# A change to a kernel

A Trainium2 kernel in Tile. Each change is traced through the code before it is run; then its result is given, and at the end why.

## The inputs

From the reference program:

~~~python
D_MODEL = 1024
BATCH = 1
SEQ = 1024
DEPTH = 1
DEC_BATCH = 8
DEC_SEQ = 4
PAST_LEN = 8192
PAGE_SIZE = 128
D_MIX = D_MODEL
D_CONV = D_MIX // 2
CONV_HEADS = 8
D_POOL = D_MIX - D_CONV
POOL_WINDOWS = (2, 4, 8, 16)
N_POOL_GROUPS = len(POOL_WINDOWS)
POOL_GC = D_POOL // N_POOL_GROUPS
POOL_MAX = max(POOL_WINDOWS)
CONV_W = 3
D_IN = 4 * D_CONV + 2 * D_POOL
EPS = 1e-6
kernel_name = "hymba_conv_pool_decoder_step"
_drawn_inputs = setup_inputs
def setup_inputs(seed: int = 0) -> dict:
    key = jax.random.key(seed)
    ks = jax.random.split(key, 12)
    f32 = jnp.float32
    x_prompt = jax.random.normal(ks[0], (BATCH, SEQ, D_MODEL), f32)
    x_sample = jax.random.normal(ks[1], (DEC_BATCH, DEC_SEQ, D_MODEL), f32)
    state_conv = jax.random.normal(ks[2], (DEPTH, DEC_BATCH, CONV_W - 1, D_CONV), f32)
    state_pool = jax.random.normal(ks[3], (DEPTH, DEC_BATCH, POOL_MAX - 1, D_POOL), f32)
    norm_g = 1.0 + 0.02 * jax.random.normal(ks[4], (DEPTH, D_MODEL), f32)
    w_in = jax.random.normal(ks[5], (DEPTH, D_MODEL, D_IN), f32) * D_MODEL ** -0.5
    conv_w = jax.random.normal(ks[6], (DEPTH, CONV_W, D_CONV), f32) * CONV_W ** -0.5
    pool_w = jax.random.normal(ks[7], (DEPTH, N_POOL_GROUPS, POOL_GC, POOL_GC), f32) * POOL_GC ** -0.5
    pool_scale = 1.0 + 0.02 * jax.random.normal(ks[8], (DEPTH, D_POOL), f32)
    w_out = jax.random.normal(ks[9], (DEPTH, D_MIX, D_MODEL), f32) * D_MIX ** -0.5
    final_g = 1.0 + 0.02 * jax.random.normal(ks[10], (D_MODEL,), f32)
    return {"x_prompt": x_prompt, "x_sample": x_sample,
            "state_conv": state_conv, "state_pool": state_pool,
            "norm_g": norm_g, "w_in": w_in, "conv_w": conv_w, "pool_w": pool_w,
            "pool_scale": pool_scale, "w_out": w_out, "final_g": final_g}
def setup_inputs(seed=0):
    import zlib
    import numpy as np
    out = dict(_drawn_inputs(seed))
    spreads = {}
    factors = {}
    for name, (base, spread) in spreads.items():
        noise = np.random.default_rng([zlib.crc32(name.encode()), seed]).standard_normal(out[name].shape)
        drawn = base * np.exp(spread * noise) if base else spread * noise
        out[name] = __import__('jax').numpy.asarray(drawn.astype(out[name].dtype))
    for name, factor in factors.items():
        out[name] = (out[name] * factor).astype(out[name].dtype)
    return out
~~~

## The kernel

This version passes the check below.

~~~python
from contextlib import ExitStack
import concourse.bass as bass
import concourse.tile as tile
from concourse import mybir
from concourse._compat import with_exitstack
F32 = mybir.dt.float32
F32R = mybir.dt.float32r
AF = mybir.ActivationFunctionType
ALU = mybir.AluOpType
ET = mybir.EngineType
P = 128
D = 1024
KD = D // P
KH = KD // 2
SEQ = 1024
NB, NS = 8, 4
NSAMP = NB * NS
TOK = SEQ + NSAMP
NT = 3
TN = TOK // NT
NG = 4
NJ = 4
TAPS = 3
PM = 16
NWARM = 10
EPS = 1e-6
PAIRS = [(("v", 0), ("zb", 0)), (("c", 0), ("u", 0)), (("za", 0), ("b", 0)),
         (("v", 3), ("zb", 3)), (("c", 1), ("u", 1)), (("za", 1), ("b", 1)),
         (("v", 2), ("zb", 2)), (("c", 2), ("u", 2)), (("za", 2), ("b", 2)),
         (("v", 1), ("zb", 1)), (("c", 3), ("u", 3)), (("za", 3), ("b", 3))]
NP = len(PAIRS)
M_ORDER = [t for pair in PAIRS for t in pair]
NF = 2
M_BASE = {"b": 0, "c": 512, "u": 1024, "za": 1536, "v": 2048, "zb": 2560}
E_ORDER = [0, 4, 7, 1, 6, 2, 5, 3]
WF = NF * P + 1
NTT = 5
T0 = NTT * P
TC = TOK - T0
NTOK = (TOK + P - 1) // P
C_CW = 0
C_PS = C_CW + TAPS * NJ
C_CNT = C_PS + NG
C_FG = C_CNT + PM
C_ALL = C_FG + KD
@with_exitstack
def trunk(ctx, tc, xt, xres, xct, w_first, w_in, w_out, pool_w, par, fg, sconv, spool,
          yt, yc_out, nconv_p, npool_p, nconv_s, npool_s):
    nc = tc.nc
    cst = ctx.enter_context(tc.tile_pool(name="cst", bufs=1))
    xp = ctx.enter_context(tc.tile_pool(name="xp", bufs=1))
    wp = ctx.enter_context(tc.tile_pool(name="wp", bufs=1))
    tp = ctx.enter_context(tc.tile_pool(name="tp", bufs=9))
    sp = ctx.enter_context(tc.tile_pool(name="sp", bufs=3))
    sm = ctx.enter_context(tc.tile_pool(name="sm", bufs=2))
    ps = ctx.enter_context(tc.tile_pool(name="ps", bufs=8, space=bass.MemoryType.PSUM))
    cols = [slice(n * TN, (n + 1) * TN) for n in range(NT)]
    both = slice(0, 2 * TN)
    MUL, ADD, SUB = ALU.mult, ALU.add, ALU.subtract
    n0, n1, n2 = cols
    vt = nc.vector.tensor_tensor
    def tmp(name, dtype=F32):
        return tp.tile([P, TOK], dtype, tag="tmp", name=name)
    def snap(name):
        return sp.tile([P, TN], F32, tag="snap", name=name)
    def bank(name):
        return ps.tile([P, 512], F32, tag="ps", name=name)
    def xtile(tag, name):
        return xp.tile([P, 2, KH, TN], F32R, tag=tag, name=name)
    wz = nc.const_aps.tensor(1.0, [P, 512], mybir.dt.bfloat16)
    pw = bank("warm")
    for _ in range(NWARM):
        nc.tensor.matmul(pw, wz[:, 0:P], wz, start=True, stop=True)
    raw = {2: xp.tile([P, KD, TN], F32, tag="xa", name="raw_2"),
           1: xp.tile([P, KD, TN], F32, tag="xc", name="raw_1"),
           0: xp.tile([P, KD, TN], F32, tag="xd", name="raw_0")}
    wfraw = wp.tile([P, KD, WF], F32, tag="wraw", name="wfraw")
    def load_x(n, k, m):
        nc.sync.dma_start(raw[n][:, k:k + m, :], xt[:, n * KD + k:n * KD + k + m, :])
    GROUPS = ((0, 1), (1, 2), (3, 2), (5, 3))
    for k, m in GROUPS:
        nc.sync.dma_start(wfraw[:, k:k + m, :], w_first[:, k:k + m, :])
        for n in (2, 0):
            load_x(n, k, m)
    for k in (0, 4):
        load_x(1, k, 4)
    wraw = {}
    def load_w(p):
        t = wp.tile([P, 4, KH * P], F32, tag="wraw", name=f"wraw_{p}")
        nc.sync.dma_start(t, w_in[:, 2 * p - 2:2 * p].rearrange("p t (h k) c -> p (t h) (k c)", h=2))
        wraw[p] = t
    eps = cst.tile([P, 1], F32, name="eps")
    nc.vector.memset(eps, EPS)
    warm = cst.tile([P, 1], F32, name="warm")
    nc.scalar.activation(warm[:, 0:1], eps, AF.Sqrt)
    ones = tmp("ones")[:, :P]
    nc.vector.memset(ones, 1.0)
    one = cst.tile([P, 1], F32, name="one")
    nc.vector.memset(one, 1.0)
    onesr = cst.tile([P, P], F32R, name="onesr")
    nc.vector.tensor_copy(onesr, ones)
    ident = sm.tile([P, 19 * NB], F32, tag="swin", name="ident")[:, :P]
    nc.gpsimd.memset(ident, 0.0)
    nc.gpsimd.affine_select(out=ident, in_=ident, compare_op=ALU.not_equal, fill=1.0, base=0,
                            pattern=[[-1, P]], channel_multiplier=1)
    ss = cst.tile([P, NTOK], F32, name="ss")
    nc.vector.memset(ss, 1.0)
    part = cst.tile([P, C_ALL], F32, name="part")
    scb = cst.tile([P, NJ, 6 * NB], F32, name="scb")
    spb = cst.tile([P, NG, 19 * NB], F32, name="spb")
    vb = cst.tile([P, PM + TOK], F32, name="vb")
    nc.vector.memset(vb[:, 0:PM], 0.0)
    up = cst.tile([P, 2 + TOK], F32, name="up")
    nc.vector.memset(up[:, 0:2], 0.0)
    ncp = cst.tile([P, NJ, 2], F32, name="ncp")
    npp = cst.tile([P, NG, PM - 1], F32, name="npp")
    R = cst.tile([P, TOK], F32, name="R")
    R2 = cst.tile([P, TOK], F32, name="R2")
    gain = cst.tile([P, KD], F32, name="gain")
    def split2(hi, lo, src):
        nc.scalar.activation(hi, src, AF.Copy)
        nc.vector.tensor_tensor(lo, src, hi.bitcast(F32), op=ALU.subtract)
    def split(dst, src):
        split2(dst[:, 0], dst[:, 1], src)
    A11, A12, A22 = xtile("xe", "A11"), xtile("xf", "A12"), xtile("xg", "A22")
    A21 = xtile("xb", "A21")
    pl = [xtile("xh", "pl_0"), xtile("xi", "pl_1")]
    blocks = {(0, 0): A11, (0, 1): A12, (1, 0): A21, (1, 1): A22, (2, 0): pl[0], (2, 1): pl[1]}
    def split_x(n, k, g):
        dst, src = blocks[n, k // KH], raw[n][:, k]
        hi, lo = (dst[:, a, k % KH] for a in range(2))
        nc.scalar.activation(hi, src, AF.Copy, scale=g)
        nc.vector.scalar_tensor_tensor(lo, src, g, hi.bitcast(F32), op0=MUL, op1=SUB)
    def wtile(i, shape, name, dtype=F32R):
        return wp.tile(shape, dtype, tag=f"wt{i}", name=name)
    w0 = [wtile(h, [P, 2, KH, 2 * P], f"w0_{h}") for h in range(2)]
    def prep_w0(k0, m):
        for h in range(2):
            a, b = max(k0, h * KH), min(k0 + m, (h + 1) * KH)
            if a < b:
                q = slice(a - h * KH, b - h * KH)
                split2(w0[h][:, 0, q], w0[h][:, 1, q], wfraw[:, a:b, :2 * P])
    pm = {}
    def project_first(n, k):
        if k == 0:
            for i in range(2):
                pm[i, n] = bank(f"pm_{i}_{n}")[:, :TN]
        for s, (a, b) in enumerate(((0, 0), (1, 0), (0, 1))):
            for i in range(2):
                nc.tensor.matmul(pm[i, n], w0[k // KH][:, a, k % KH, i * P:(i + 1) * P],
                                 blocks[n, k // KH][:, b, k % KH],
                                 start=k == 0 and s == 0, stop=k == KD - 1 and s == 2)
    unit = {}
    slot = {}
    tw = {}
    def make_t(p, steps=(0, 1)):
        w = wraw[p]
        if 0 in steps:
            tw[p] = wp.tile([P, 4, KH * P], F32, tag="tw", name=f"tw_{p}")
        t = tw[p]
        if 0 in steps:
            vt(t[:, 0:2], w[:, 2:4], w[:, 0::2], op=SUB)
        if 1 in steps:
            vt(t[:, 2], w[:, 3], t[:, 0], op=SUB)
            vt(t[:, 3], w[:, 1], t[:, 2], op=SUB)
    def make_unit(p, u):
        if p not in slot:
            q = slot[p - 1]
            slot[p] = {"a": q["spare"], "d": q["a"], "c": q["c"], "b": q["d"], "spare": q["b"]}
        t = wtile(slot[p][u], [P, 2, 2, KH * P], f"w{u}_{p}")
        src = {"a": wraw, "b": wraw, "c": tw, "d": tw}[u][p][:, 0:2 if u in "ac" else 4][:, -2:]
        split(t, src)
        unit[p, u] = t
    WHERE = {"B21": ("a", 1), "B11": ("a", 0), "B12": ("b", 0), "B22": ("b", 1),
             "T1": ("c", 0), "T3": ("c", 1), "T2": ("d", 0), "T4": ("d", 1)}
    def block(pt, p, w, x, first, last):
        u, i = WHERE[w]
        t = unit[p, u]
        seq = [(k, a, b) for k in range(KH) for a, b in ((0, 1), (1, 0))]
        seq += [(k, 0, 0) for k in range(KH)]
        for s, (k, a, b) in enumerate(seq):
            nc.tensor.matmul(pt, t[:, a, i, k * P:(k + 1) * P], x[:, b, k],
                             start=first and s == 0, stop=last and s == len(seq) - 1,
                             skip_group_check=True)
    def load_rows(t, xk):
        nc.sync.dma_start(xk, xres[t * P:(t + 1) * P])
        return xk
    def square_rows(t, xk):
        nc.scalar.activation(xk, xk, AF.Square, accum_out=ss[:, t:t + 1])
    REST = 2 * TN - T0
    def squares_head(acc):
        sh = tmp("sq_h")[:, :KD * REST].rearrange("p (k c) -> p k c", k=KD)
        nc.scalar.activation(sh, raw[1][:, :, TN - REST:], AF.Square)
        return sh
    def sums_head(acc, sh):
        vt(sh[:, :4], sh[:, :4], sh[:, 4:], op=ADD)
        vt(sh[:, :2], sh[:, :2], sh[:, 2:4], op=ADD)
        vt(acc[:, :REST], sh[:, 0], sh[:, 1], op=ADD)
    def squares_last():
        sq = []
        for k in range(0, KD, 3):
            t = tmp(f"sq_{k}").rearrange("p (k c) -> p k c", c=TN)[:, :min(3, KD - k)]
            nc.scalar.activation(t, raw[2][:, k:min(k + 3, KD)], AF.Square)
            sq.append(t)
        return sq
    def sums_last(acc, sq):
        out = acc[:, REST:TC]
        vt(sq[0], sq[0], sq[1], op=ADD)
        vt(sq[0][:, :2], sq[0][:, :2], sq[2], op=ADD)
        yield
        vt(out, sq[0][:, 0], sq[0][:, 1], op=ADD)
        vt(out, out, sq[0][:, 2], op=ADD)
    def sums_rest(acc):
        pt = bank("rest")
        for t in range(NTT, NTOK):
            m = min(P, TOK - t * P)
            i = t - NTT
            nc.tensor.matmul(pt[:m, i:i + 1], acc[:, i * P:i * P + m], one, start=True, stop=True)
        nc.scalar.copy(ss[:, NTT:NTOK - 1], pt[:, :NTOK - 1 - NTT])
        nc.scalar.copy(ss[:NSAMP, NTOK - 1:], pt[:NSAMP, NTOK - 1 - NTT:NTOK - NTT])
    def rows():
        mru = sm.tile([P, 3, NTOK], F32, tag="mru", bufs=1, name="mru")
        ms, r, u = mru[:, 0], mru[:, 1], mru[:, 2]
        nc.vector.tensor_scalar(ms, ss, 1.0 / D, EPS, op0=ALU.mult, op1=ALU.add)
        nc.scalar.activation(u, ms, AF.Sqrt)
        nc.vector.reciprocal(r, u)
        nc.vector.tensor_tensor(u, ms, r, op=ALU.mult)
        nc.vector.tensor_tensor(u, u, r, op=ALU.mult)
        nc.vector.tensor_scalar(u, u, -0.5, 1.5, op0=ALU.mult, op1=ALU.add)
        nc.vector.tensor_tensor(r, r, u, op=ALU.mult)
        rh = sm.tile([P, NTOK], F32R, tag="rh", bufs=1, name="rh")
        nc.scalar.activation(rh, r, AF.Copy)
        vt(u, r, rh.bitcast(F32), op=ALU.subtract)
        dh, dl = (tp.tile([P, TOK], F32R, tag="tmp", name=f"diag_{a}") for a in range(2))
        for t in range(NTOK):
            m = min(P, TOK - t * P)
            nc.scalar.activation(dh[:, t * P:t * P + m], ident[:, :m], AF.Copy, scale=rh[:, t:t + 1].bitcast(F32))
            nc.vector.tensor_scalar(dl[:, t * P:t * P + m], ident[:, :m], u[:, t:t + 1], None, op0=ALU.mult)
        return dh, dl
    def rows_out(diag):
        for n in range(NT):
            pt = bank(f"pr_{n}")[:, :TN]
            for a in (1, 0):
                nc.tensor.matmul(pt, onesr, diag[a][:, cols[n]], start=a == 1, stop=a == 0)
            nc.scalar.copy(R[:, cols[n]], pt)
        nc.scalar.activation(R2, R, AF.Square)
    def sums_row(sums, name):
        w = sums.shape[1]
        pt = bank(f"pr_{name}")[:, :w]
        two = [tp.tile([P, TOK], F32R, tag="tmp", name=f"two_{a}_{name}")[:, :w] for a in range(2)]
        split2(two[0], two[1], sums)
        for a in (1, 0):
            nc.tensor.matmul(pt, onesr, two[a], start=a == 1, stop=a == 0)
        return pt
    def rows_rsqrt(out, pt, name):
        t = tp.tile([P, 512], F32, tag="tmp", name=f"rt_{name}")[:, :pt.shape[1]]
        nc.scalar.activation(t, pt, AF.Sqrt, scale=1.0 / D, bias=eps[:, 0:1])
        nc.vector.reciprocal(out, t)
        nc.vector.scalar_tensor_tensor(t, pt, D * EPS, out, op0=ALU.add, op1=ALU.mult)
        nc.vector.tensor_tensor(t, t, out, op=ALU.mult)
        nc.vector.tensor_scalar(t, t, -0.5 / D, 1.5, op0=ALU.mult, op1=ALU.add)
        nc.vector.tensor_tensor(out, out, t, op=ALU.mult)
    def silu(z):
        nc.scalar.activation(z, z, AF.Silu)
    done = []
    spill = []
    def finish_mix(m, name):
        done.append(m)
        if len(done) < KD:
            d = tc.dram_tile([P, TOK], F32, name=f"spill_{name}")
            nc.sync.dma_start(d, m)
            spill.append(d)
    pooled = {}
    szb = {}
    pws = cst.tile([P, 2, NG, P], F32R, name="pws")
    def after_v(g):
        w = 2 << g
        nc.scalar.copy(spb[:, g, 15 * NB:], vb[:, PM + SEQ:])
        nc.scalar.copy(npp[:, g, :], vb[:, PM + SEQ - 15:PM + SEQ])
        a, sa = vb, spb[:, g, :]
        bufs = [tmp(f"win_{g}_{z}") for z in range(min(g + 1, 2))]
        sbufs = [sm.tile([P, 19 * NB], F32, tag="swin", name=f"swin_{g}_{z}") for z in range(min(g + 1, 2))]
        st = 0
        for l in range(g + 1):
            s = 1 << l
            lo2 = 2 * s
            o, so = bufs[l % 2], sbufs[l % 2]
            nc.vector.tensor_tensor(o[:, lo2:PM + SEQ], a[:, lo2:PM + SEQ], a[:, lo2 - s:PM + SEQ - s], op=ALU.add)
            st += s
            nc.vector.tensor_tensor(so[:, st * NB:], sa[:, st * NB:], sa[:, (st - s) * NB:(19 - s) * NB], op=ALU.add)
            a, sa = o, so
        pt = tmp(f"pl_{g}")
        nc.vector.scalar_tensor_tensor(pt[:, 0:SEQ], a[:, PM:PM + SEQ], 1.0 / w, vb[:, PM:PM + SEQ],
                                       op0=ALU.mult, op1=ALU.subtract)
        nc.vector.scalar_tensor_tensor(pt[:, SEQ:], sa[:, 15 * NB:], 1.0 / w, spb[:, g, 15 * NB:],
                                       op0=ALU.mult, op1=ALU.subtract)
        e = w - 1
        ft = sm.tile([P, PM], F32, tag="first", bufs=1, name=f"first_{g}")
        nc.vector.tensor_tensor(ft[:, :e], a[:, PM:PM + e], part[:, C_CNT:C_CNT + e], op=ALU.mult)
        nc.vector.tensor_tensor(pt[:, 0:e], ft[:, :e], vb[:, PM:PM + e], op=ALU.subtract)
        two = [tmp(f"pooled_{g}_{a}", F32R) for a in range(2)]
        split2(two[0], two[1], pt)
        pooled[g] = two
    def pool_linear(g):
        m = tmp(f"yb_{g}")
        for n in range(NT):
            pt = bank(f"pp_{g}_{n}")
            for s, (a, b) in enumerate(((0, 1), (1, 0), (0, 0))):
                nc.tensor.matmul(pt[:, :TN], pws[:, a, g, :], pooled[g][b][:, cols[n]],
                                 start=(s == 0), stop=(s == 2))
            nc.vector.scalar_tensor_tensor(m[:, cols[n]], pt[:, :TN], part[:, C_PS + g:C_PS + g + 1],
                                           szb[g][:, cols[n]], op0=ALU.mult, op1=ALU.mult)
        finish_mix(m, f"b_{g}")
    keep = {}
    def after_u(j):
        nc.scalar.copy(scb[:, j, 2 * NB:], up[:, 2 + SEQ:])
        nc.scalar.copy(ncp[:, j, :], up[:, SEQ:SEQ + 2])
        yc = tmp(f"yc_{j}")
        cw = [part[:, C_CW + 4 * t + j:C_CW + 4 * t + j + 1] for t in range(TAPS)]
        nc.scalar.activation(yc[:, :SEQ], up[:, 0:SEQ], AF.Copy, scale=cw[0])
        nc.scalar.activation(yc[:, SEQ:], scb[:, j, 0:NSAMP], AF.Copy, scale=cw[0])
        for t in (1, 2):
            nc.vector.scalar_tensor_tensor(yc[:, :SEQ], up[:, t:t + SEQ], cw[t], yc[:, :SEQ],
                                           op0=ALU.mult, op1=ALU.add)
            nc.vector.scalar_tensor_tensor(yc[:, SEQ:], scb[:, j, t * NB:t * NB + NSAMP], cw[t],
                                           yc[:, SEQ:], op0=ALU.mult, op1=ALU.add)
        vt(yc, yc, R, op=MUL)
        keep["yc"] = yc
    def strassen(p, S1, S2, S3, S4, hooks):
        (q, j), (_, _) = PAIRS[p]
        if q == "v":
            left = vb[:, PM:]
            right = szb[j] = tmp(f"szb_{j}")
            scale = R
        elif q == "c":
            left, right = tmp(f"t_{j}"), tmp(f"um_{j}")
            scale = R2
        else:
            left, right = tmp(f"z_{j}"), tmp(f"y_{j}")
            scale = R
        def plain(i, name):
            pt = bank(name)[:, :TN]
            block(pt, p, ("B11", "B12")[i], pl[0], True, False)
            block(pt, p, ("B21", "B22")[i], pl[1], False, True)
            return pt
        a = bank(f"a_{p}")[:, :TN]
        s1 = snap(f"s1_{p}")
        block(a, p, "B11", A11, True, False)
        nc.scalar.copy(s1, a)
        b = bank(f"b_{p}")[:, :TN]
        block(b, p, "T2", S2, True, False)
        t1 = snap(f"t1_{p}")
        vt(t1, b, s1, op=ADD)
        c = bank(f"c_{p}")[:, :TN]
        block(c, p, "T1", S1, True, False)
        hooks.get("rest", lambda: None)()
        pL = plain(0, f"l_{p}")
        hooks.get("rows", lambda: None)()
        vt(left[:, n2], pL, scale[:, n2], op=MUL)
        block(a, p, "B21", A12, False, True)
        vt(left[:, n0], a, scale[:, n0], op=MUL)
        block(b, p, "T3", S3, False, False)
        t2 = snap(f"t2_{p}")
        vt(t2, b, s1, op=ADD)
        vt(right[:, n1], c, t2, op=ADD)
        hooks["early"]()
        pR = plain(1, f"r_{p}")
        if q == "v":
            vt(right[:, n2], pR, R[:, n2], op=MUL)
        elif q == "c":
            vt(up[:, 2 + 2 * TN:], pR, left[:, n2], op=MUL)
        else:
            nc.scalar.copy(right[:, n2], pR)
        hooks["middle"]()
        block(b, p, "T4", A22, False, True)
        vt(left[:, n1], b, s1, op=ADD)
        vt(left[:, n1], left[:, n1], scale[:, n1], op=MUL)
        block(c, p, "B22", S4, False, True)
        vt(right[:, n0], c, t1, op=ADD)
        hooks["late"]()
        if q == "v":
            after_v(j)
            vt(right[:, both], right[:, both], R[:, both], op=MUL)
            silu(right)
        elif q == "c":
            vt(up[:, 2:2 + 2 * TN], right[:, both], left[:, both], op=MUL)
            after_u(j)
        else:
            silu(left)
            vt(left, left, keep["yc"], op=MUL)
            vt(right, right, left, op=MUL)
            finish_mix(right, f"a_{j}")
    szb[0] = tmp("szb_0")
    heads = [vb[:, PM:], szb[0]]
    with tc.manual_schedule(engines={ET.PE, ET.Activation, ET.DVE, ET.Pool}):
        for k0, m in GROUPS:
            prep_w0(k0, m)
            for k in range(k0, k0 + m):
                for n in (2, 0):
                    split_x(n, k, wfraw[:, k, 2 * P:])
                    project_first(n, k)
        nc.vector.tensor_copy(gain.rearrange("p (k o) -> p k o", o=1), wfraw[:, :, 2 * P:])
        gk = [gain[:, k:k + 1] for k in range(KD)]
        load_w(1)
        nc.sync.dma_start(part, par)
        xk = [load_rows(t, q[:, :D]) for t, q in enumerate((R, R2, up[:, 2:]))]
        slot[1] = {"a": 2, "b": 3, "d": 4, "c": 0}
        slot[2] = {"a": 1, "d": 2, "c": 0, "b": 4, "spare": 3}
        acc = tmp("acc")
        for k in range(KD):
            split_x(1, k, gk[k])
            project_first(1, k)
        sh = squares_head(acc)
        S3f, S2f, S1f = raw[1][:, :KH], raw[1][:, KH:], raw[0][:, :KH]
        vt(S3f, raw[0][:, :KH], raw[1][:, :KH], op=SUB)
        make_unit(1, "a")
        for k in range(KH):
            nc.scalar.activation(S3f[:, k], S3f[:, k], AF.Copy, scale=gk[k])
        for k in range(KH):
            nc.vector.scalar_tensor_tensor(S2f[:, k], S2f[:, k], gk[KH + k], S3f[:, k], op0=MUL, op1=SUB)
        make_t(1)
        make_unit(1, "b")
        for i in range(2):
            nc.scalar.copy(heads[i][:, n2], pm[i, 2])
        sq = squares_last()
        make_unit(1, "d")
        S2 = xtile("xa", "S2")
        split(S2, S2f)
        S3 = xtile("xb", "S3")
        split(S3, S3f)
        make_unit(1, "c")
        x34 = wtile(1, [P, 2, D], "x34", F32)
        xk += [load_rows(t, x34[:, t - 3]) for t in (3, 4)]
        load_w(2)
        for k in range(KH):
            nc.vector.scalar_tensor_tensor(S1f[:, k], S1f[:, k], gk[k], S2f[:, k], op0=MUL, op1=ADD)
        for t in (3, 4, 2):
            square_rows(t, xk[t])
        t_0, um = tmp("t_0"), up[:, 2:]
        def plain1(i):
            pt = bank(f"lr{i}_1")[:, :TN]
            block(pt, 1, ("B11", "B12")[i], pl[0], True, False)
            block(pt, 1, ("B21", "B22")[i], pl[1], False, True)
            return pt
        pL = plain1(0)
        pa, pb, pc = (bank(f"{q}_1")[:, :TN] for q in "abc")
        s1, t1, t2 = (snap(f"{q}_1") for q in ("s1", "t1", "t2"))
        block(pa, 1, "B11", A11, True, False)
        nc.scalar.copy(s1, pa)
        pR = plain1(1)
        block(pa, 1, "B21", A12, False, True)
        S4f = [tp.tile([P, 2, TN], F32, tag="tmp", name=f"S4f_{h}") for h in range(2)]
        for k in range(KH):
            nc.vector.scalar_tensor_tensor(S4f[k // 2][:, k % 2], raw[0][:, KH + k], gk[KH + k], S2f[:, k],
                                           op0=MUL, op1=SUB)
        S1 = xtile("xc", "S1")
        split(S1, S1f)
        make_unit(2, "a")
        for n in (0, 1):
            for i in range(2):
                nc.scalar.copy(heads[i][:, cols[n]], pm[i, n])
        block(pb, 1, "T2", S2, True, False)
        vt(t1, pb, s1, op=ADD)
        S4 = xtile("xd", "S4")
        for h in range(2):
            ks = slice(2 * h, 2 * h + 2)
            split2(S4[:, 0, ks], S4[:, 1, ks], S4f[h])
        block(pc, 1, "T1", S1, True, False)
        nc.scalar.copy(t_0[:, n2], pL)
        make_t(2, (0,))
        nc.scalar.copy(t_0[:, n0], pa)
        block(pb, 1, "T3", S3, False, False)
        vt(t2, pb, s1, op=ADD)
        vt(um[:, n1], pc, t2, op=ADD)
        make_t(2, (1,))
        make_unit(2, "d")
        for t in range(2):
            square_rows(t, xk[t])
        block(pb, 1, "T4", A22, False, True)
        vt(t_0[:, n1], pb, s1, op=ADD)
        make_unit(2, "c")
        block(pc, 1, "B22", S4, False, True)
        vt(um[:, n0], pc, t1, op=ADD)
        for _ in sums_last(acc, sq):
            pass
        sums_head(acc, sh)
        make_unit(2, "b")
        vt(up[:, 2 + 2 * TN:], pR, t_0[:, n2], op=MUL)
        vt(up[:, 2:2 + 2 * TN], um[:, both], t_0[:, both], op=MUL)
    diag = []
    nc.sync.dma_start(scb[:, :, 0:2 * NB], sconv)
    nc.sync.dma_start(spb[:, :, 0:15 * NB], spool)
    def scale_heads():
        vt(up[:, 2:], up[:, 2:], R2, op=MUL)
        after_u(0)
        vt(vb[:, PM:], vb[:, PM:], R, op=MUL)
        vt(szb[0], szb[0], R, op=MUL)
        silu(szb[0])
        pwraw = tmp("pwraw")[:, :NG * P].rearrange("p (g c) -> p g c", c=P)
        nc.sync.dma_start(pwraw, pool_w)
        split(pws, pwraw)
        after_v(0)
    def rest():
        sums_rest(acc)
        diag.extend(rows())
    def rows_2():
        rows_out(diag)
    def pair(p):
        nxt = p + 1 < NP
        def early():
            if nxt:
                load_w(p + 1)
                make_t(p + 1)
                make_unit(p + 1, "a")
        def middle():
            if nxt:
                make_unit(p + 1, "d")
                make_unit(p + 1, "c")
        def late():
            if nxt:
                make_unit(p + 1, "b")
            if p == 2:
                scale_heads()
        hooks = {"early": early, "middle": middle, "late": late}
        if p == 2:
            hooks.update(rest=rest, rows=rows_2)
        strassen(p, S1, S2, S3, S4, hooks)
        if p == 3:
            pool_linear(0)
        if PAIRS[p - 1][0][0] == "v":
            pool_linear(PAIRS[p - 1][0][1])
    with tc.manual_schedule(engines={ET.PE}):
        for p in range(2, NP):
            pair(p)
    nc.sync.dma_start(npool_p, npp)
    nc.sync.dma_start(npool_s, spb[:, :, 4 * NB:])
    nc.sync.dma_start(nconv_p, ncp)
    nc.sync.dma_start(nconv_s, scb[:, :, 4 * NB:])
    wo, mix = {}, {}
    fgt = vb[:, :D]
    nc.sync.dma_start(fgt, fg.partition_broadcast(P))
    WO_TAG = [(wp, "wraw"), (wp, "tw")]
    WO_TAG += [(wp, f"wt{slot[NP - 1][u]}") for u in ("spare", "a", "c", "d", "b")] + [(xp, "xd")]
    MIX_TAG = ["xe", "xc", "xa", "xf", "xb", "xh", "xi", "xg"]
    for k in range(KD):
        pool, tag = WO_TAG[k]
        wr = tp.tile([P, D], F32, tag="tmp", name=f"woraw_{k}")
        nc.sync.dma_start(wr, w_out[:, k])
        wo[k] = pool.tile([P, 2, D], F32R, tag=tag, name=f"wo_{k}")
        split(wo[k], wr)
        if k < KD - 1:
            mr = tmp(f"mixraw_{k}")
            nc.sync.dma_start(mr, spill[k])
        else:
            mr = done[k]
        mix[k] = xp.tile([P, 2, TOK], F32R, tag=MIX_TAG[k], name=f"mix_{k}")
        split(mix[k], mr)
    PASSES = ((1, 0), (0, 1), (0, 0))
    zt = {}
    def load_zt(t):
        zt[t] = tp.tile([P, D], F32, tag="tmp", name=f"zt_{t}")
        nc.sync.dma_start(zt[t], xres[t * P:(t + 1) * P])
    def pieces(t):
        cut = (0, 512, 768, 1024) if t == NTT - 1 else (0, 512, 1024)
        return [(slice(a, b), bank(f"po_{t}_{a}")[:, :b - a]) for a, b in zip(cut, cut[1:])]
    def out_mm(c, pt, t, k):
        for s, (a, b) in enumerate(PASSES):
            nc.tensor.matmul(pt, mix[k][:, b, t * P:(t + 1) * P], wo[k][:, a, c],
                             start=(k == 0 and s == 0), stop=(k == KD - 1 and s == 2))
    def out_tail(t, pcs):
        z = zt[t]
        last = t == NTT - 1
        ss = sm.tile([P, 3], F32, tag="ss", name=f"ss_{t}")
        for i, (c, pt) in enumerate(pcs):
            nc.vector.tensor_tensor(z[:, c], pt, z[:, c], op=ALU.add)
            nc.scalar.activation(pt, z[:, c], AF.Square, accum_out=ss[:, i:i + 1])
        rest = sm.tile([P, 2], F32, tag="rest", name=f"rest_{t}")
        if len(pcs) == 3:
            nc.vector.tensor_tensor(rest[:, 1:2], ss[:, 0:1], ss[:, 1:2], op=ALU.add)
        head = rest[:, 1:2] if len(pcs) == 3 else ss[:, 0:1]
        nc.vector.tensor_scalar(rest[:, 0:1], head, 1.0 / D, EPS, op0=ALU.mult, op1=ALU.add)
        nc.vector.tensor_scalar(rest[:, 1:2], rest[:, 0:1], -0.5, None, op0=ALU.mult)
        if last:
            for c, _ in pcs[:-1]:
                nc.vector.tensor_tensor(z[:, c], z[:, c], fgt[:, c], op=ALU.mult)
            G, H = 384, pcs[-1][0].start
            zg = tp.tile([P, D - H], F32, tag="tmp", name="zg")
            nc.gpsimd.tensor_tensor(zg, z[:, H:], fgt[:, H:], op=ALU.mult)
        i = len(pcs) - 1
        four = sm.tile([P, 4], F32, tag="four", name=f"four_{t}")
        s1, h, r, u = (four[:, q:q + 1] for q in range(4))
        nc.scalar.activation(s1, ss[:, i:i + 1], AF.Sqrt, scale=1.0 / D, bias=rest[:, 0:1])
        nc.vector.scalar_tensor_tensor(h, ss[:, i:i + 1], -0.5 / D, rest[:, 1:2], op0=ALU.mult, op1=ALU.add)
        nc.vector.reciprocal(r, s1)
        nc.vector.tensor_scalar(u, r, r[:, 0:1], h[:, 0:1], op0=ALU.mult, op1=ALU.mult)
        nc.vector.scalar_tensor_tensor(r, u, 1.5, r, op0=ALU.add, op1=ALU.mult)
        rows = slice(t * P, (t + 1) * P)
        if last:
            nc.vector.tensor_scalar(z[:, :G], z[:, :G], r[:, 0:1], None, op0=ALU.mult)
            nc.scalar.activation(z[:, G:H], z[:, G:H], AF.Copy, scale=r[:, 0:1])
            nc.vector.tensor_scalar(z[:, H:], zg, r[:, 0:1], None, op0=ALU.mult)
            nc.sync.dma_start(yt[rows, :G], z[:, :G])
            nc.scalar.dma_start(yt[rows, G:], z[:, G:])
        else:
            nc.vector.scalar_tensor_tensor(z, z, r[:, 0:1], fgt, op0=ALU.mult, op1=ALU.mult)
            nc.sync.dma_start(yt[rows], z)
    zc = {}
    def load_zc(d):
        t = tp.tile([P, 2, TC], F32, tag="tmp", name=f"zc_{d}")
        nc.sync.dma_start(t, xct[:, d:d + 2, :])
        for q in range(2):
            zc[d + q] = t[:, q, :]
        zc[d, 2] = t
    first = [0, 1, 2]
    for t in first:
        load_zt(t)
    pcs = {t: pieces(t) for t in first}
    for k in range(KD):
        for t in first:
            for c, pt in pcs[t]:
                out_mm(c, pt, t, k)
    for t in first:
        out_tail(t, pcs[t])
    for d in range(0, KD, 2):
        load_zc(d)
    accc = R2[:, :TC]
    for d in range(KD):
        pt = bank(f"pc_{d}")[:, :TC]
        for k in range(KD):
            for s, (a, b) in enumerate(PASSES):
                nc.tensor.matmul(pt, wo[k][:, a, d * P:(d + 1) * P], mix[k][:, b, T0:],
                                 start=(k == 0 and s == 0), stop=(k == KD - 1 and s == 2))
        nc.vector.tensor_tensor(zc[d], pt, zc[d], op=ALU.add)
        if d == 0:
            nc.scalar.activation(accc, zc[d], AF.Square)
        else:
            nc.scalar.activation(pt, zc[d], AF.Square)
            nc.vector.tensor_tensor(accc, pt, accc, op=ALU.add)
    def chan_tail():
        rc = R[:, :TC]
        rows_rsqrt(rc, sums_row(accc, "c"), "c")
        for d0, m in ((0, 2), (2, 2), (4, 2), (6, 2)):
            for d in range(d0, d0 + m):
                nc.vector.scalar_tensor_tensor(zc[d], zc[d], part[:, C_FG + d:C_FG + d + 1], rc,
                                               op0=ALU.mult, op1=ALU.mult)
            nc.sync.dma_start(yc_out[:, d0:d0 + m, :], zc[d0, m])
    for t in range(len(first), NTT):
        load_zt(t)
    for t in range(len(first), NTT):
        p2 = pieces(t)
        for i, (c, pt) in enumerate(p2):
            for k in range(KD):
                out_mm(c, pt, t, k)
            if t == len(first) and i == 0:
                chan_tail()
        out_tail(t, p2)
_INS = [
    ("xt", (P, NT * KD, TN)), ("xres", (T0, D)), ("xct", (P, KD, TC)), ("w_first", (P, KD, WF)),
    ("w_in", (P, len(M_ORDER) - NF, KD, P)),
    ("w_out", (P, KD, D)), ("pool_w", (P, NG, P)), ("par", (P, C_ALL)), ("fg", (D,)),
    ("sconv", (P, NJ, 2 * NB)), ("spool", (P, NG, 15 * NB)),
]
_OUTS = [
    ("yt", (T0, D)), ("yc", (P, KD, TC)), ("nconv_p", (P, NJ, 2)), ("npool_p", (P, NG, PM - 1)),
    ("nconv_s", (P, NJ, 2 * NB)), ("npool_s", (P, NG, 15 * NB)),
]
def _lay_out(x_prompt, x_sample, state_conv, state_pool, norm_g, w_in, conv_w, pool_w,
             pool_scale, w_out, final_g):
    import numpy as np
    f = lambda a: np.asarray(a, dtype=np.float32)
    x = np.concatenate([f(x_prompt)[0], f(x_sample).transpose(1, 0, 2).reshape(NSAMP, D)], axis=0)
    xt = x.reshape(NT, TN, KD, P).transpose(3, 0, 2, 1).reshape(P, NT * KD, TN)
    xct = x[T0:].reshape(TC, KD, P).transpose(2, 1, 0)
    w = f(w_in)[0]
    wi = np.stack([
        w[:, M_BASE[q] + i * P:M_BASE[q] + (i + 1) * P].reshape(KD, P, P).transpose(1, 0, 2)
        for q, i in M_ORDER], axis=1)
    wf = np.concatenate([wi[:, :NF].transpose(0, 2, 1, 3).reshape(P, KD, NF * P),
                         f(norm_g)[0].reshape(KD, P).T[:, :, None]], axis=2)
    wo = f(w_out)[0].reshape(KD, P, D)[E_ORDER].transpose(1, 0, 2)
    par = np.concatenate([
        f(conv_w)[0].reshape(TAPS * NJ, P).T,
        f(pool_scale)[0].reshape(NG, P).T,
        np.broadcast_to((1.0 / np.arange(1, PM + 1)).astype(np.float32), (P, PM)),
        f(final_g).reshape(KD, P).T,
    ], axis=1)
    sc = f(state_conv)[0].reshape(NB, 2, NJ, P).transpose(3, 2, 1, 0).reshape(P, NJ, 2 * NB)
    sp = f(state_pool)[0].reshape(NB, 15, NG, P).transpose(3, 2, 1, 0).reshape(P, NG, 15 * NB)
    arrays = dict(xt=xt, xres=x[:T0], xct=xct, w_first=wf, w_in=wi[:, NF:], w_out=wo,
                  pool_w=f(pool_w)[0].transpose(1, 0, 2), par=par, fg=f(final_g), sconv=sc, spool=sp)
    return {f"in_{n}_dram": np.ascontiguousarray(arrays[n]) for n, _ in _INS}
def _give_back(r):
    import numpy as np
    yt, yc, ncp, npp, ncs, nps = (np.asarray(r[f"out_{n}_dram"]) for n, _ in _OUTS)
    c = np.ascontiguousarray
    y = np.concatenate([yt, yc.transpose(2, 1, 0).reshape(TC, D)], axis=0)
    return (
        c(y[:SEQ].reshape(1, SEQ, D)),
        c(y[SEQ:].reshape(NS, NB, D).transpose(1, 0, 2)),
        c(ncp.transpose(2, 1, 0).reshape(1, 1, 2, NJ * P)),
        c(npp.transpose(2, 1, 0).reshape(1, 1, 15, NG * P)),
        c(ncs.reshape(P, NJ, 2, NB).transpose(3, 2, 1, 0).reshape(1, NB, 2, NJ * P)),
        c(nps.reshape(P, NG, 15, NB).transpose(3, 2, 1, 0).reshape(1, NB, 15, NG * P)),
    )
def kernel(**inputs):
    import concourse.bacc as _bacc
    from concourse.bass_utils import run_bass_kernel_spmd as _run
    arrays = _lay_out(**inputs)
    nc = _bacc.Bacc("TRN2", target_bir_lowering=False, num_devices=1, dynamic_dma_scratch_size=1024)
    args = [nc.dram_tensor(f"in_{n}_dram", s, F32, kind="ExternalInput").ap() for n, s in _INS]
    args += [nc.dram_tensor(f"out_{n}_dram", s, F32, kind="ExternalOutput").ap() for n, s in _OUTS]
    with tile.TileContext(nc) as tc:
        trunk(tc, *args)
    r = _run(nc, [arrays], core_ids=[0])
    return _give_back(r.results[0])
~~~

## The check

Each version is built for the chip and then run in the instruction-level simulator with its race detector on. The run must end, and the outputs must be finite and agree with the reference within bounds. A version can fail by a data race, a semaphore race, a deadlock, NaN or inf, wrong values, a read of memory that it has not written, or a refusal by the build. The simulator fills memory that was never written with NaN and refuses most reads of bytes that still belong to an earlier tile. Tile gives a tile its slot at its first write; tiles of one tag take their slots in the order in which the code first writes them, while other ready work may be reordered; a deadlock over slots is found when the kernel is built.

## Change 1, to the kernel above

~~~diff
--- before.py
+++ after.py
@@ -77,7 +77,7 @@
     wfraw = wp.tile([P, KD, WF], F32, tag="wraw", name="wfraw")
     def load_x(n, k, m):
         nc.sync.dma_start(raw[n][:, k:k + m, :], xt[:, n * KD + k:n * KD + k + m, :])
-    GROUPS = ((0, 1), (1, 2), (3, 2), (5, 3))
+    GROUPS = ((0, 1), (1, 1), (2, 1), (3, 2), (5, 3))
     for k, m in GROUPS:
         nc.sync.dma_start(wfraw[:, k:k + m, :], w_first[:, k:k + m, :])
         for n in (2, 0):
@@ -326,6 +326,13 @@
                                            yc[:, SEQ:], op0=ALU.mult, op1=ALU.add)
         vt(yc, yc, R, op=MUL)
         keep["yc"] = yc
+    begun = {}
+    def first_a(p):
+        a = bank(f"a_{p}")[:, :TN]
+        s1 = snap(f"s1_{p}")
+        block(a, p, "B11", A11, True, False)
+        nc.scalar.copy(s1, a)
+        begun[p] = a, s1
     def strassen(p, S1, S2, S3, S4, hooks):
         (q, j), (_, _) = PAIRS[p]
         if q == "v":
@@ -338,33 +345,40 @@
         else:
             left, right = tmp(f"z_{j}"), tmp(f"y_{j}")
             scale = R
-        def plain(i, name):
+        def plain(i, name, hook=None):
             pt = bank(name)[:, :TN]
             block(pt, p, ("B11", "B12")[i], pl[0], True, False)
+            if hook:
+                hook()
             block(pt, p, ("B21", "B22")[i], pl[1], False, True)
             return pt
-        a = bank(f"a_{p}")[:, :TN]
-        s1 = snap(f"s1_{p}")
-        block(a, p, "B11", A11, True, False)
-        nc.scalar.copy(s1, a)
+        if p not in begun:
+            first_a(p)
+        a, s1 = begun[p]
         b = bank(f"b_{p}")[:, :TN]
         block(b, p, "T2", S2, True, False)
         t1 = snap(f"t1_{p}")
         vt(t1, b, s1, op=ADD)
         c = bank(f"c_{p}")[:, :TN]
         block(c, p, "T1", S1, True, False)
+        pL = plain(0, f"l_{p}")
         hooks.get("rest", lambda: None)()
-        pL = plain(0, f"l_{p}")
-        hooks.get("rows", lambda: None)()
-        vt(left[:, n2], pL, scale[:, n2], op=MUL)
+        def scaled():
+            vt(left[:, n2], pL, scale[:, n2], op=MUL)
+            vt(left[:, n0], a, scale[:, n0], op=MUL)
+        if "rows" not in hooks:
+            vt(left[:, n2], pL, scale[:, n2], op=MUL)
         block(a, p, "B21", A12, False, True)
-        vt(left[:, n0], a, scale[:, n0], op=MUL)
+        if "rows" not in hooks:
+            vt(left[:, n0], a, scale[:, n0], op=MUL)
         block(b, p, "T3", S3, False, False)
         t2 = snap(f"t2_{p}")
         vt(t2, b, s1, op=ADD)
         vt(right[:, n1], c, t2, op=ADD)
         hooks["early"]()
-        pR = plain(1, f"r_{p}")
+        pR = plain(1, f"r_{p}", hooks.get("rows"))
+        if "rows" in hooks:
+            scaled()
         if q == "v":
             vt(right[:, n2], pR, R[:, n2], op=MUL)
         elif q == "c":
@@ -420,8 +434,9 @@
             nc.vector.scalar_tensor_tensor(S2f[:, k], S2f[:, k], gk[KH + k], S3f[:, k], op0=MUL, op1=SUB)
         make_t(1)
         make_unit(1, "b")
-        for i in range(2):
-            nc.scalar.copy(heads[i][:, n2], pm[i, 2])
+        for n in (2, 0):
+            for i in range(2):
+                nc.scalar.copy(heads[i][:, cols[n]], pm[i, n])
         sq = squares_last()
         make_unit(1, "d")
         S2 = xtile("xa", "S2")
@@ -429,13 +444,10 @@
         S3 = xtile("xb", "S3")
         split(S3, S3f)
         make_unit(1, "c")
-        x34 = wtile(1, [P, 2, D], "x34", F32)
-        xk += [load_rows(t, x34[:, t - 3]) for t in (3, 4)]
         load_w(2)
+        make_unit(2, "a")
         for k in range(KH):
             nc.vector.scalar_tensor_tensor(S1f[:, k], S1f[:, k], gk[k], S2f[:, k], op0=MUL, op1=ADD)
-        for t in (3, 4, 2):
-            square_rows(t, xk[t])
         t_0, um = tmp("t_0"), up[:, 2:]
         def plain1(i):
             pt = bank(f"lr{i}_1")[:, :TN]
@@ -447,34 +459,35 @@
         s1, t1, t2 = (snap(f"{q}_1") for q in ("s1", "t1", "t2"))
         block(pa, 1, "B11", A11, True, False)
         nc.scalar.copy(s1, pa)
+        for t in (2, 0, 1):
+            square_rows(t, xk[t])
+        xk += [load_rows(t, xk[t - 3]) for t in (3, 4)]
         pR = plain1(1)
         block(pa, 1, "B21", A12, False, True)
+        block(pb, 1, "T2", S2, True, False)
+        vt(t1, pb, s1, op=ADD)
         S4f = [tp.tile([P, 2, TN], F32, tag="tmp", name=f"S4f_{h}") for h in range(2)]
         for k in range(KH):
             nc.vector.scalar_tensor_tensor(S4f[k // 2][:, k % 2], raw[0][:, KH + k], gk[KH + k], S2f[:, k],
                                            op0=MUL, op1=SUB)
         S1 = xtile("xc", "S1")
         split(S1, S1f)
-        make_unit(2, "a")
-        for n in (0, 1):
-            for i in range(2):
-                nc.scalar.copy(heads[i][:, cols[n]], pm[i, n])
-        block(pb, 1, "T2", S2, True, False)
-        vt(t1, pb, s1, op=ADD)
+        for i in range(2):
+            nc.scalar.copy(heads[i][:, n1], pm[i, 1])
         S4 = xtile("xd", "S4")
         for h in range(2):
             ks = slice(2 * h, 2 * h + 2)
             split2(S4[:, 0, ks], S4[:, 1, ks], S4f[h])
-        block(pc, 1, "T1", S1, True, False)
+        first_a(2)
         nc.scalar.copy(t_0[:, n2], pL)
-        make_t(2, (0,))
+        make_t(2)
         nc.scalar.copy(t_0[:, n0], pa)
         block(pb, 1, "T3", S3, False, False)
         vt(t2, pb, s1, op=ADD)
+        make_unit(2, "d")
+        block(pc, 1, "T1", S1, True, False)
         vt(um[:, n1], pc, t2, op=ADD)
-        make_t(2, (1,))
-        make_unit(2, "d")
-        for t in range(2):
+        for t in (3, 4):
             square_rows(t, xk[t])
         block(pb, 1, "T4", A22, False, True)
         vt(t_0[:, n1], pb, s1, op=ADD)
~~~

### Trace

1. The hunks in order.
 - `GROUPS` gains an entry: (1,1), (2,1) in place of (1,2). It touches the DMAs into `wfraw` and `raw`, and `prep_w0`.
 - New `begun` and `first_a(p)`: a PSUM bank `a_{p}`, a `snap` tile `s1_{p}`, block B11, and the ACT copy.
 - `strassen`: takes `a, s1` from `begun`; `plain` gets a hook; `rest` moves after `pL`; `rows` moves inside `pR`; `scaled()` runs after `pR` for pair 2.
 - Heads for n = 2 and 0 are copied before `squares_last`.
 - `x34` (tag wt1) is removed; `make_unit(2, "a")` moves up; the first squares move.
 - `square_rows` for 2, 0, 1 follow the `s1` copy; rows 3 and 4 are loaded over `xk[0]` and `xk[1]`.
 - T2 and `t1` move up; heads n1 are copied alone; `first_a(2)` comes before T3; `make_t(2)` is whole; the T1 block moves after `t2`.

2. `GROUPS`. The covered k are 0; 1; 2; 3,4; 5,6,7, so all eight are covered once. `prep_w0(2,1)`: h=0 gives a=2, b=3; h=1 gives a=4, b=3 and is skipped. `prep_w0(3,2)`: h=0 gives 3..4, h=1 gives 4..5. Every `w0` column is split before `project_first` reads it, since each group is prepared before its k loop.

3. Slots of tag wt1. `w0_1` held wt1 until the last `project_first(1, 7)`. Unit (2,"a") now takes wt1 directly through `slot[2]` a = 1. It reads `wraw_2`, whose single `wraw` slot must be free of `wraw_1`. The readers of `wraw_1` are `make_t(1)`, unit a and unit b, all issued before `load_w(2)`. This closes on `make_unit(1, "b")` standing earlier.

4. Row squares. `xk[0]` is `R[:, :D]`, `xk[1]` is `R2[:, :D]`. The squares for t = 2, 0, 1 are written before `load_rows(t, xk[t - 3])`, so the DMA depends on the ACT reads and in-place writes of the same tiles. The squares for 3 and 4 come later and fill `ss[:, 3:5]`. `R` and `R2` are rewritten only in `rows_out`, in pair 2. `up[:, 2:]` held row 2, and `um` writes come after its square. All accesses are tracked.

5. PSUM banks in the manual block. First writes: warm, six pm, `lr0_1`, `a_1`, `lr1_1`, `b_1`, `a_2`, `c_1`. Eight are used up to `lr0_1`. `a_1` takes warm's slot. `lr1_1` and `b_1` take the slots of pm for n = 2 and 0, copied out earlier on ACT. At `a_2` the live tiles are lr0, a_1, lr1, b_1 and a_2, plus pm for n = 1 until its copies; at most 7. `c_1` makes 8 at the most. No shortage.

6. Banks in pair 2. At `rows_2` the live ones are a_2, b_2, c_2, l_2 and r_2, since `scaled()` has not read a and l. Then pr_0, pr_1 and pr_2 make 8. The `rest` bank is released by its ACT copies, which do not depend on R. Eight fit, exactly. `r_2` is an open accumulation with a hook between its two blocks, but it has its own bank, so no `first_mm` of another group clears its bits; the clearing reaches only the bank written, as the Trainium skill's PSUM page states.

7. `scaled()` reads `a` after B21 and `pL` after its stop; `scale` is R, filled by `rows_out` before. For other pairs the two multiplications keep their places. Values hold.

8. Units of pair 2. `make_unit(2,"d")` goes to wt2, which held unit (1,"a"); its last reader is `block(pa, 1, "B21", ...)`, earlier. `make_unit(2,"c")` goes to wt0, which held unit (1,"c"). Its last readers are T1 and T3, and both precede it even after the move. `tw_2` waits for the split of `tw_1` into units d and c, which are earlier. Tag `tmp` (9 slots): acc, sq_h, szb_0, sq_0, sq_3, sq_6, t_0 and two S4f make nine, with `ones` released. No new `tmp` tile is added.

9. Tag `snap`, `sp` with `bufs=3`. The tiles of pair 1 are `s1, t1, t2`. Does the moved `s1_2` still fit? First writes now:
 - `nc.scalar.copy(s1, pa)`: s1_1, slot 1.
 - `vt(t1, pb, s1, op=ADD)`: t1_1, slot 2.
 - `first_a(2)` with `nc.scalar.copy(s1, a)`: s1_2, slot 3.
 - `vt(t2, pb, s1, op=ADD)`: t2_1, a fourth tile.
 In the old code t2_1 was third, and s1_2 came only in pair 2.

10. Can any of the three be released before t2_1 is written?
 - s1_1 is read by the `t2` write itself and again by `vt(t_0[:, n1], pb, s1, op=ADD)`, after T4. T4 accumulates into `pb` and must follow the read of `pb` by `t2`. DVE is also in manual order, so that reader stands behind `t2`.
 - t1_1 is read last by `vt(um[:, n0], pc, t1, op=ADD)`, which follows `vt(um[:, n1], pc, t2, op=ADD)`, a reader of t2_1.
 - s1_2 is read by `vt(t1, b, s1, op=ADD)` in pair 2, where `b` comes from T2 of pair 2. That T2 block reads unit (2,"d"), whose second half DVE writes in `make_unit(2, "d")`, which stands behind `t2` in DVE's manual order. The reader also needs a snap slot of its own, for its output.
 All three releases depend on t2_1, which has no slot. This is a cycle.

11. Could s1_2 be put off so that t2_1 takes slot 3? Tiles of one tag are first written in code order, and ACT is in the `manual_schedule` list, so the copy in `first_a(2)` keeps its place ahead of t2_1. s1_2 itself needs only unit (2,"a"), A11 and a bank, all available. The order therefore does not bend, and no changed line raises `bufs=3`.

12. Weighing. The DMA, weight, PSUM and `tmp` changes close. The snap shortage holds on every schedule: four tiles must live at once in three slots. The forecast is a deadlock over slots at the write of `t2_1`, found when the kernel is built and before any value is computed.

Verdict before the run: it deadlocks (chance of passing: 3 in 100).

### Result

The version deadlocked.

~~~text
DeadlockException: Deadlock detected!
Tile wraw_3_753 (needed by I-754, InstDMACopy from kernel.py::90) is waiting for a slot of tag 'wraw' of pool 'wp' (bufs=1); all of that tag's slots are held by wraw_2_410.
Tile t2_1_450 (needed by I-568, InstTensorTensor from kernel.py::486) is waiting for a slot of tag 'snap' of pool 'sp' (bufs=3); all of that tag's slots are held by s1_1_448, s1_2_536, t1_1_449.
Tile wb_2_623 (needed by I-624, InstActivation from kernel.py::121) is waiting for a slot of tag 'wt4' of pool 'wp' (bufs=1); all of that tag's slots are held by wd_1_398.
If the tiles on a line above must be live at the same time, raise bufs= for their tag or give some of them another tag.
  line 725, in kernel: with tile.TileContext(nc) as tc:
~~~

## Trying a fix

Steps 9 and 10 found it: t2_1 waits for tag snap (bufs=3), held by s1_1, s1_2 and t1_1; the wraw_3 and wt4 lines follow. A fourth 1408-byte buffer would take SBUF past 224 KiB, so t2 goes into um[:, n1], its sum's own destination.

~~~diff
--- before.py
+++ after.py
@@ -457,5 +457,6 @@
         pL = plain1(0)
         pa, pb, pc = (bank(f"{q}_1")[:, :TN] for q in "abc")
-        s1, t1, t2 = (snap(f"{q}_1") for q in ("s1", "t1", "t2"))
+        s1, t1 = (snap(f"{q}_1") for q in ("s1", "t1"))
+        t2 = um[:, n1]
         block(pa, 1, "B11", A11, True, False)
         nc.scalar.copy(s1, pa)
~~~

Pair 1 now takes two snap slots and s1_2 the third; pair 2 gets t1_2 and t2_2 from the releases of s1_1 and t1_1. The columns um[:, n1] held row 2, already squared, and the second sum overwrites its own input element by element. No memory is added. The remaining risk is a fault hidden behind the deadlock, in the exact fit of eight PSUM banks in pair 2 or the reordered tmp tiles; both recounts close. Chance of passing: 88 in 100.

The patched version passed the check.

The pass confirms that two pair-1 snapshots plus `s1_2` fit the three buffers; the patched version was not run on a chip. The patch cures the fault for the check and keeps the whole change, the early `first_a(2)` included. The `t2` write now also waits for row 2's square, as the sum into those columns did. Giving `s1` the columns `t_0[:, n1]` would be another place by the code. The space total for a fourth buffer was not tested.

## Why change 1 failed

A tile takes a slot at its first write, in code order within its tag (this comes from the setting of the check), and a slot comes back only after the tile's last use. Before the change, pair 1 wrote its three snapshots into the three buffers, and pair 2 wrote its first one later, when the `t2` write no longer depended on a free buffer.

On a chip. The build stops while the instructions are being ordered, so no program exists and nothing reaches a chip.

The trace in hindsight. The forecast before the first run was right. Steps 9 to 11 decided it, and their conclusion holds.

Step 4 is false in "`R` and `R2` are rewritten only in `rows_out`". `accc = R2[:, :TC]` and `rc = R[:, :TC]` are also written near the end, long after the row squares, so its conclusion stands.

Step 8 did not follow unit (2,"b") into wt4, held by `wd_1`. The message lists it, but as a consequence of the stalled T4.

The pass of the patched version settles the doubts on PSUM banks, `tmp` slots and the moved squares for the simulator only.

To carry over. When a change starts the next stage's first product early, count the tiles of each shared tag in first-write order across both stages, and check whether the last reader of every holder stands behind the tile still waiting for a slot; one holder that is released without it is enough to let it in.
